# A change to a kernel

A Trainium2 kernel in raw Bass. Each change is traced through the code before it is run; then its result is given, and at the end why.

## The inputs

From the reference program:

~~~python
D_MODEL = 1024
BATCH = 1
SEQ = 512
DEPTH = 1
HEAD_DIM = 64
PLE_DIM = 256
RMS_EPS = 1e-6
DIL_HEADS = 8
DIL_PATTERNS = ((128, 1), (512, 4), (2048, 16))
DIL_BLOCK = 128
NSA_HEADS = 8
NSA_KV_HEADS = 2
CMP_BLOCK = 32
CMP_STRIDE = 16
CMP_HIDDEN = 256
SLC_BLOCK = 64
SLC_TOP_N = 16
SLC_FORCE = 1e9
WIN_SIZE = 512
WIN_BLOCK = 128
NSA_Q_CHUNK = 64
N_EXPERTS = 64
TOP_K = 8
N_GROUPS = 8
TOP_GROUPS = 4
EXPERT_HIDDEN = 256
SHARED_HIDDEN = 256
ROUTED_SCALE = 2.5
MOE_BLOCK = 256
A_WIDTH = DIL_HEADS * HEAD_DIM
B_WIDTH = NSA_HEADS * HEAD_DIM
KV_WIDTH = NSA_KV_HEADS * HEAD_DIM
IN_SIZES = (A_WIDTH, A_WIDTH, A_WIDTH, B_WIDTH, KV_WIDTH, KV_WIDTH, KV_WIDTH, KV_WIDTH, KV_WIDTH, KV_WIDTH, 3 * NSA_HEADS, D_MODEL, D_MODEL)
IN_COLS = sum(IN_SIZES)
kernel_name = "hybrid_dilated_nsa_moe_block"
~~~

The reference program's inputs, by name, type and shape:

~~~text
x: float32 [1, 512, 1024]
p: float32 [1, 1, 512, 256]
g_mix: float32 [1, 1024]
w_in: float32 [1, 1024, 4888]
cmp_pos_k: float32 [1, 32, 64]
cmp_w1_k: float32 [1, 2048, 256]
cmp_b1_k: float32 [1, 256]
cmp_w2_k: float32 [1, 256, 64]
cmp_pos_v: float32 [1, 32, 64]
cmp_w1_v: float32 [1, 2048, 256]
cmp_b1_v: float32 [1, 256]
cmp_w2_v: float32 [1, 256, 64]
w_branch_a: float32 [1, 512, 1024]
w_branch_b: float32 [1, 512, 1024]
w_out: float32 [1, 1024, 1024]
g_ffn: float32 [1, 1024]
w_router: float32 [1, 1024, 64]
router_bias: float32 [1, 64]
w_gate: float32 [1, 64, 1024, 256]
w_up: float32 [1, 64, 1024, 256]
w_down: float32 [1, 64, 256, 1024]
ws_gate: float32 [1, 1024, 256]
ws_up: float32 [1, 1024, 256]
ws_down: float32 [1, 256, 1024]
g_ple: float32 [1, 1024]
w_ple_gate: float32 [1, 1024, 1024]
w_ple: float32 [1, 256, 1024]
g_final: float32 [1024]
~~~

## The kernel

This version passes the check below. Parts that the changes do not touch are left out, as marked.

~~~python
from contextlib import ExitStack
import numpy as np
import concourse.bass as bass
from concourse import mybir
F32 = mybir.dt.float32
I32 = mybir.dt.int32
ALU = mybir.AluOpType
ACT = mybir.ActivationFunctionType
AX_X = mybir.AxisListType.X
P = 128
S = 512
D = 1024
NT = S // P
KD = D // P
DH = 64
NH = 8
PLE = 256
EPS = 1e-6
BIG = 1e30
WIDTH_A = NH * DH
COL_QA, COL_KA, COL_VA, COL_QB = 0, WIDTH_A, 2 * WIDTH_A, 3 * WIDTH_A
COL_KCR = 4 * WIDTH_A
COL_VCR, COL_KS, COL_VS, COL_KW, COL_VW, COL_GN = (COL_KCR + 128 * i for i in range(1, 7))
COL_GA = COL_GN + 3 * NH
COL_GB = COL_GA + D
CMP_STRIDE, CMP_BLOCK = 16, 32
NC = S // CMP_STRIDE - 1
NE = 64
NG = 8
EH = 256
CAP = 128
ROUTED_SCALE = 2.5
NOV = (S * 8 - NE) // CAP
NPAD = 2
# ... lines 35 to 74 left out
def build(nc, a, dbg=None):
# ... lines 76 to 78 left out
    xn2_d = nc.dram_tensor("xn2_rows", (S, D), F32, kind="Internal").ap()
    rows_d = nc.dram_tensor("expert_rows", (S * 8, D), F32, kind="Internal").ap()
    ctx = ExitStack()
    with ctx:
        def sb(name, shape, dt=F32):
            return ctx.enter_context(nc.sbuf_tensor("sb_" + name, shape, dt))
        def ps(name, shape, dt=F32):
            return ctx.enter_context(nc.psum_tensor(name, shape, dt))
        def sem(name):
            return ctx.enter_context(nc.semaphore(name))
        cst = sb("cst", [P, ncst])
        C = {k: cst[:, o:o + n] for k, (o, n) in place.items()}
        ident = C["ident"]
        h = sb("h", [P, NT, D])
        xnT = sb("xnT", [P, KD, S])
        y = sb("y", [P, NT, D])
        gateT = sb("gateT", [P, 2 * KD, S])
        r1 = sb("r1", [P, 6144])
        r2 = sb("r2", [P, 8192])
        r3 = sb("r3", [P, 8192])
        work = sb("work", [P, 7152])
        small = sb("small", [P, 448])
        bank = [ps(f"bank{i}", [P, 512]) for i in range(8)]
        def psv(i, *shape):
            n = int(np.prod(shape))
            v = bank[i][:, 0:n]
            if len(shape) == 2:
                return v.rearrange("p (a b) -> p a b", a=shape[0])
            return v
        def chunks(ap):
            return ap.rearrange("(k p) n -> p k n", p=P)
# ... lines 110 to 118 left out
        ms, rr = small[:, 96:100], small[:, 100:104]
        def load_norm_gain(eng, dst, src, s):
            eng.dma_start(dst, src.partition_broadcast(P)).then_inc(s, 16)
# ... lines 122 to 127 left out
            def _(sp):
                for t in range(NT):
                    sp.dma_start(h[:, t, :], a["x"][0, t * P:(t + 1) * P, :]).then_inc(s_x[t], 16)
                sp.dma_start(cst[:, :], a["cst"]).then_inc(s_cst, 16)
                sp.dma_start(gn_w, w_in[:, :, COL_GN:COL_GN + 24]).then_inc(s_gn, 16)
                for i, col in enumerate((COL_QA, COL_KA, COL_VA)):
                    sp.dma_start(wA[:, i], w_in[:, :, col:col + P]).then_inc(s_wA[i], 16)
                sp.dma_start(wfA, w_in[:, :, COL_GA:COL_GA + 256]).then_inc(s_wf, 16)
            @block.gpsimd
            def _(pool):
                load_norm_gain(pool, gbc, a["g_mix"][0], s_g)
                pool.wait_ge(s_cst, 16)
                for t in range(NT):
                    pool.wait_ge(s_ms, t + 1)
                    nc.gpsimd.tensor_tensor(rr[:, t:t + 1], ms[:, t:t + 1], C["nhalf"][:, 0:1], ALU.pow).then_inc(s_rr, 1)
            @block.vector
            def _(dve):
                for t in range(NT):
                    dve.wait_ge(s_x[t], 16)
                    norm_sums(dve, t, h[:, t, :], y[:, t, :], ms).then_inc(s_ms, 1)
                dve.wait_ge(s_g, 16)
                for t in range(NT):
                    dve.wait_ge(s_rr, t + 1)
                    nc.vector.scalar_tensor_tensor(out=y[:, t, :], in0=h[:, t, :], scalar=rr[:, t:t + 1], in1=gbc,
                                                   op0=ALU.mult, op1=ALU.mult).then_inc(s_xn, 1)
                for k in range(0, KD, 2):
                    dve.wait_ge(s_tp, k + 1)
                    nc.vector.tensor_copy(xnT[:, k, :], bank[k][:, :]).then_inc(s_tc, 1)
# ... lines 156 to 172 left out
            def _(act):
                for k in range(1, KD, 2):
                    act.wait_ge(s_tp, k + 1)
                    nc.scalar.copy(xnT[:, k, :], bank[k][:, :]).then_inc(s_ng, 1)
                act.wait_ge(s_nsa, 1)
                nc.scalar.activation(gates, psv(0, NT, 24), ACT.Sigmoid)
# ... lines 179 to 206 left out
        A = {n: sem("a_" + n) for n in names.split()}
        B = {n: sem("b_" + n) for n in names.split()}
# ... lines 209 to 215 left out
        BS, BT, BV, BJ, BF = (0, 1), 2, (3, 4), (5, 6), 7
# ... lines 217 to 386 left out
            def _(act):
                with act.Fori(0, 4) as it:
                    attend_act(act, unitsA, it, A, lambda u, w: rowsum[:, w:w + 1])
# ... lines 390 to 395 left out
            def _(sp):
                sp.wait_ge(B["projected"], 9)
                load_b_group(sp, w_in, wBk, wBq, wBv, 1, s_wB)
                sp.wait_ge(B["f_done"], 4)
                sp.dma_start(wfB, w_in[:, :, COL_GB + 512:COL_GB + 1024]).then_inc(s_wfB, 16)
                sp.wait_ge(B["projected"], 18)
                sp.dma_start(wo, chunks(a["w_out"][0])).then_inc(s_wo, 16)
                for i, n in enumerate("ab"):
                    sp.dma_start(wm[:, i], a["w_branch_" + n][0].rearrange("(k p) n -> p k n", p=P)).then_inc(s_wm, 16)
# ... lines 405 to 503 left out
            def _(act):
                with act.Fori(0, 2) as it:
                    for i in range(2):
                        act.wait_ge(s_hid, 2 * it + i + 1)
                        for c in range(2):
                            nc.scalar.activation(hTc[:, i, c, 0:NC], bank[BJ[1 - i]][:, c * 32:c * 32 + NC], ACT.Gelu_apprx_tanh,
                                                 bias=b1c[:, 2 * i + c:2 * i + c + 1]).then_inc(s_gelu, 1)
                    attend_act(act, unitsB, it, B, lambda u, w: rsum3[:, u["group"] % 2, u["br"]:u["br"] + 1])
        if "yb" in dbg:
            dump(nc, sem("d3"), dbg["yb"], y[:, :, 512:1024])
        mT = xnT
        yT = r1[:, 0:4096].rearrange("p (k n) -> p k n", k=KD)
        wsg = r1[:, 0:4096].rearrange("p (i k n) -> p i k n", i=2, k=KD)
        wsd = r1[:, 4096:6144].rearrange("p (c n) -> p c n", c=2)
        xn2T = gateT[:, 0:KD, :]
        wr = gateT[:, KD, 0:512].rearrange("p (k n) -> p k n", k=KD)
        rb = gateT[:, KD + 1, 0:NE]
        gbc2 = gateT[:, KD + 2:KD + 4, :].rearrange("p a b -> p (a b)")
        xpart = small[:, 96:104]
        NEP = NE + NPAD
        at = [0]
        def wk(n, *dims):
            v = work[:, at[0]:at[0] + n]
            at[0] += n
            if len(dims) == 2:
                return v.rearrange("p (a b) -> p a b", a=dims[0])
            if len(dims) == 3:
                return v.rearrange("p (a b c) -> p a b c", a=dims[0], b=dims[1])
            return v
        posm = wk(NEP * NT, NEP, NT)
        tokw = wk(NEP * NT * 3, NEP, NT, 3)
        wts = wk(NEP)
        dstf = wk(NEP)
        didx = wk(2).bitcast(I32)
        etab = wk(NOV).bitcast(I32)
        ntot = wk(1).bitcast(I32)
        q128 = wk(NOV)
        idx = wk(2).bitcast(I32)
        onehot = wk(NT * CAP, NT, CAP)
        xgT = wk(KD * CAP, KD, CAP)
        sg, hid = wk(EH), wk(EH)
        hT = wk(2 * CAP, 2, CAP)
        at_moe = at[0]
# ... lines 547 to 559 left out
        shid = y
        cn = "yt_done yt_dve yt_act sig merged_pe merged wo_done h_done ms rr xn stored xt_done xt_dve xt_act r_done sco mask pos_pe posd cnt_pe nov ov_pe gu_done silu hid hT_pe hT dn_done dn_out".split()
        M = {n: sem("m_" + n) for n in cn}
        s_ws, s_wr, s_g2, s_W = sem("s_ws"), sem("s_wr"), sem("s_g2"), [[sem(f"s_Wgu{b}"), sem(f"s_Wd{b}")] for b in range(2)]
        W = [r3[:, 0:6144], r2[:, 0:6144]]
        Wgu = [w[:, 0:4096].rearrange("p (i k n) -> p i k n", i=2, k=KD) for w in W]
        Wd = [w[:, 4096:6144].rearrange("p (c n) -> p c n", c=2) for w in W]
        xg = [r3[:, 6144 + b * D:6144 + (b + 1) * D] for b in range(2)]
        osb = [r2[:, 6144 + b * D:6144 + (b + 1) * D] for b in range(2)]
        def by_expert(name, par):
            if name == "w_down":
                v = a[name][0].rearrange("(e b) (p c) n -> e b p c n", b=2, c=2)
            else:
                v = a[name][0].rearrange("(e b) (p k) n -> e b p k n", b=2, k=KD)
            return v[:, par]
        def load_gu(sp, e2, par):
            for i, n in enumerate(("w_gate", "w_up")):
                sp.dma_start(Wgu[par][:, i], by_expert(n, par)[e2]).then_inc(s_W[par][0], 16)
        def load_d(sp, e2, par):
            sp.dma_start(Wd[par], by_expert("w_down", par)[e2]).then_inc(s_W[par][1], 16)
        with nc.Block() as block:
            @block.sync
            def _(sp):
                sp.wait_ge(M["merged"], KD)
                sp.dma_start(wr, chunks(a["w_router"][0])).then_inc(s_wr, 16)
                sp.dma_start(rb, a["router_bias"][0].partition_broadcast(P)).then_inc(s_wr, 16)
                sp.dma_start(gbc2, a["g_ffn"][0].partition_broadcast(P)).then_inc(s_g2, 16)
                for i, n in enumerate(("ws_gate", "ws_up")):
                    sp.dma_start(wsg[:, i], chunks(a[n][0])).then_inc(s_ws, 16)
                sp.dma_start(wsd, a["ws_down"][0].rearrange("(c p) n -> p c n", p=P)).then_inc(s_ws, 16)
                load_gu(sp, 0, 0)
                load_d(sp, 0, 0)
                for t in range(NT):
                    sp.wait_ge(M["xn"], t + 1)
                    sp.dma_start(xn2_d[t * P:(t + 1) * P, :], y[:, t, :]).then_inc(M["stored"], 16)
                sp.wait_ge(M["wo_done"], NT)
                load_gu(sp, 0, 1)
                load_d(sp, 0, 1)
                sp.wait_ge(M["stored"], 16 * NT)
            @block.gpsimd
            def _(pool):
                for t in range(NT):
                    pool.wait_ge(M["ms"], t + 1)
                    nc.gpsimd.tensor_tensor(xpart[:, 4 + t:5 + t], xpart[:, t:t + 1], C["nhalf"][:, 0:1], ALU.pow).then_inc(M["rr"], 1)
            @block.tensor
            def _(pe):
# ... lines 606 to 717 left out
            def _(dve):
# ... lines 719 to 740 left out
                    nc.vector.tensor_copy(xn2T[:, 0:4, t * P:(t + 1) * P], psv(4, 4, P)).then_inc(M["xt_dve"], 1)
# ... lines 742 to 838 left out
                for t in range(NT):
                    dve.wait_ge(M["silu"], t + 1)
                    nc.vector.tensor_tensor(shid[:, t, 0:EH], shid[:, t, 256:512], bank[t][:, EH:2 * EH], ALU.mult).then_inc(M["hid"], 1)
                for t in range(NT):
                    dve.wait_ge(M["dn_done"], t + 1)
                    for i in range(2):
                        hh = h[:, t, i * 512:(i + 1) * 512]
                        nc.vector.tensor_tensor(hh, hh, bank[5 + i if t % 2 == 0 else i][:, :], ALU.add).then_inc(M["dn_out"], 1)
        if "h1" in dbg:
            dump(nc, sem("d4"), dbg["h1"], h[:, :, :])
        if "wts" in dbg:
            dump(nc, sem("d5"), dbg["wts"], tokw[:, 0:NE])
        xg_f = [sem(f"s_xg{b}") for b in range(2)]
        stored = [sem(f"s_stored{b}") for b in range(2)]
        row_free = sem("s_row_free")
        dn = "oh list idx xt_pe xt_dve xt_act gu silu hid hT_pe hT dn o_dve o_act".split()
        E = {n: sem("e_" + n) for n in dn}
        BL, BX, BH, BT2, BO = 0, (1, 2), 3, 4, (5, 6)
        NIT = NE // 2
        wgp = gateT[:, 0:2 * KD, :].rearrange("p (k i) n -> p k (i n)", k=KD)
        wpl = work[:, 5104:7152].rearrange("p (c n) -> p c n", c=2)
        s_tail, s_xz, s_tick2, s_tick3 = sem("s_tail"), sem("s_xz"), sem("s_tick2"), sem("s_tick3")
        def list_products(pe, e, s):
            for t in range(NT):
                last = nc.tensor.matmul(bank[BL][:, 0:3], onehot[:, t, :], tokw[:, e, t, :], start=t == 0, stop=t == NT - 1)
            last.then_inc(s["list"], 1)
        def gathered_transposes(pe, half, src, s):
            rows = src.rearrange("q (p k) -> q k p", k=KD)
            for k in range(4 * half, 4 * half + 4):
                last = nc.tensor.transpose(bank[BX[half]][:, (k % 4) * P:(k % 4 + 1) * P], rows[:, k, :], ident)
            last.then_inc(s["xt_pe"], 1)
        def up_products(pe, wgu, s):
            for k in range(KD):
                last = nc.tensor.matmul(bank[BH][:, :], xgT[:, k, :], wgu[:, :, k, :], start=k == 0, stop=k == KD - 1)
            last.then_inc(s["gu"], 1)
        def hidden_transposes(pe, s):
            rows = hid.rearrange("q (p c) -> q c p", c=2)
            for c in range(2):
                last = nc.tensor.transpose(bank[BT2][:, c * P:(c + 1) * P], rows[:, c, :], ident)
            last.then_inc(s["hT_pe"], 1)
        def down_products(pe, wd, s):
            for i in range(2):
                for c in range(2):
                    last = nc.tensor.matmul(bank[BO[i]][:, :], hT[:, c, :], wd[:, c, i * 512:(i + 1) * 512],
                                            start=c == 0, stop=c == 1)
            last.then_inc(s["dn"], 1)
        with nc.Block() as block:
            @block.sync
            def _(sp):
                sp.dma_start(wgp, chunks(a["w_ple_gate"][0])).then_inc(s_tail, 16)
                with sp.Fori(1, NIT) as it:
                    for b in range(2):
                        sp.wait_ge(E["gu"], 2 * it + b - 1)
                        sp.sem_inc(s_tick3, 1)
                        load_gu(sp, it, b)
                        sp.wait_ge(E["dn"], 2 * it + b - 1)
                        sp.sem_inc(s_tick3, 1)
                        load_d(sp, it, b)
            @block.gpsimd
            def _(pool):
                def gather(b):
                    pool.indirect_dma_start(out=xg[b], out_offset=None, in_=xn2_d,
                                            in_offset=bass.IndirectOffsetOnAxis(ap=idx[:, b:b + 1], axis=0),
                                            bounds_check=S - 1, oob_is_err=False).then_inc(xg_f[b], 16)
                def scatter(b):
                    pool.indirect_dma_start(out=rows_d, out_offset=bass.IndirectOffsetOnAxis(ap=didx[:, b:b + 1], axis=0),
                                            in_=osb[b], in_offset=None, bounds_check=8 * S - 1, oob_is_err=False).then_inc(stored[b], 16)
                for b in range(2):
                    pool.sem_inc(row_free, 1)
                    nc.gpsimd.memset(xg[b], 0.0).then_inc(s_xz, 1)
                pool.wait_ge(s_xz, 2)
                for b in range(2):
                    pool.wait_ge(E["idx"], b + 1)
                    gather(b)
                with pool.Fori(0, NIT) as it:
                    for b in range(2):
                        pool.wait_ge(E["idx"], 2 * it + b + 3)
                        pool.sem_inc(s_tick2, 1)
                        gather(b)
                        pool.wait_ge(E["o_dve"], 2 * it + b + 2)
                        pool.wait_ge(E["o_act"], 2 * it + b + 2)
                        pool.sem_inc(s_tick2, 1)
                        scatter(b)
                        pool.wait_ge(stored[b], 16 * it + 16)
                        pool.sem_inc(row_free, 1)
                for b in range(2):
                    pool.wait_ge(xg_f[b], 16 * (NIT + 1))
            @block.tensor
            def _(pe):
                for b in range(2):
                    pe.wait_ge(E["oh"], b + 1)
                    list_products(pe, b, E)
                pe.wait_ge(xg_f[0], 16)
                gathered_transposes(pe, 0, xg[0], E)
                gathered_transposes(pe, 1, xg[0], E)
                with pe.Fori(0, NIT) as it:
                    for b in range(2):
                        n = 2 * it + b
                        pe.wait_ge(E["xt_dve"], n + 1)
                        pe.wait_ge(E["xt_act"], n + 1)
                        pe.wait_ge(s_W[b][0], 32 * it + 32)
                        up_products(pe, Wgu[b], E)
                        pe.wait_ge(xg_f[1 - b], 16 * it + 16 + 16 * b)
                        gathered_transposes(pe, 0, xg[1 - b], E)
                        pe.wait_ge(E["hid"], n + 1)
                        hidden_transposes(pe, E)
                        gathered_transposes(pe, 1, xg[1 - b], E)
                        pe.wait_ge(E["oh"], n + 3)
                        list_products(pe, n + 2, E)
                        pe.wait_ge(E["hT"], n + 1)
                        pe.wait_ge(s_W[b][1], 16 * it + 16)
                        pe.wait_ge(E["o_dve"], n + 1)
                        pe.wait_ge(E["o_act"], n + 1)
                        down_products(pe, Wd[b], E)
            @block.vector
            def _(dve):
                def one_hot(e):
                    nc.vector.tensor_tensor(onehot, C["slot"].unsqueeze(1).to_broadcast([P, NT, CAP]),
                                            posm[:, e, :].unsqueeze(2).to_broadcast([P, NT, CAP]), ALU.is_equal).then_inc(E["oh"], 1)
                def take_list(b, e, n):
                    dve.wait_ge(E["list"], n)
                    nc.vector.tensor_scalar(idx[:, b:b + 1], bank[BL][:, 0:1], float(S), None, ALU.add).then_inc(E["idx"], 1)
                    nc.vector.tensor_copy(wts[:, bass.ds(e, 1)], bank[BL][:, 1:2])
                    nc.vector.tensor_scalar(dstf[:, bass.ds(e, 1)], bank[BL][:, 2:3], float(8 * S), None, ALU.add)
                dve.sem_inc(E["o_dve"], 1)
                for b in range(2):
                    one_hot(b)
                    take_list(b, b, b + 1)
                dve.wait_ge(E["xt_pe"], 1)
                nc.vector.tensor_copy(xgT[:, 0:4, :], psv(BX[0], 4, P)).then_inc(E["xt_dve"], 1)
                with dve.Fori(0, NIT) as it:
                    for b in range(2):
                        n = 2 * it + b
                        one_hot(n + 2)
                        dve.wait_ge(E["xt_pe"], 2 * n + 3)
                        nc.vector.tensor_copy(xgT[:, 0:4, :], psv(BX[0], 4, P)).then_inc(E["xt_dve"], 1)
                        dve.wait_ge(E["silu"], n + 1)
                        nc.vector.tensor_tensor(hid, sg, bank[BH][:, EH:2 * EH], ALU.mult).then_inc(E["hid"], 1)
                        take_list(b, n + 2, n + 3)
                        dve.wait_ge(E["dn"], n + 1)
                        dve.wait_ge(row_free, n + 1)
                        nc.vector.tensor_copy(didx[:, b:b + 1], dstf[:, bass.ds(n, 1)])
                        nc.vector.tensor_scalar(osb[b][:, 0:512], bank[BO[0]][:, :], wts[:, bass.ds(n, 1)], None, ALU.mult).then_inc(E["o_dve"], 1)
            @block.scalar
            def _(act):
                act.sem_inc(E["o_act"], 1)
                act.wait_ge(E["xt_pe"], 2)
                nc.scalar.copy(xgT[:, 4:8, :], psv(BX[1], 4, P)).then_inc(E["xt_act"], 1)
                with act.Fori(0, NIT) as it:
                    for b in range(2):
                        n = 2 * it + b
                        act.wait_ge(E["gu"], n + 1)
                        nc.scalar.activation(sg, bank[BH][:, 0:EH], ACT.Silu).then_inc(E["silu"], 1)
                        act.wait_ge(E["hT_pe"], n + 1)
                        nc.scalar.copy(hT, psv(BT2, 2, P)).then_inc(E["hT"], 1)
                        act.wait_ge(E["xt_pe"], 2 * n + 4)
                        nc.scalar.copy(xgT[:, 4:8, :], psv(BX[1], 4, P)).then_inc(E["xt_act"], 1)
                        act.wait_ge(E["dn"], n + 1)
                        act.wait_ge(row_free, n + 1)
                        nc.scalar.activation(osb[b][:, 512:1024], bank[BO[1]][:, :], ACT.Copy, scale=wts[:, bass.ds(n, 1)]).then_inc(E["o_act"], 1)
        V = {n: sem("v_" + n) for n in dn + ["xg", "stored", "gate_up", "down", "slotq"]}
        slotq, w_v = sg[:, 0:CAP], sg[:, CAP:CAP + 1]
        with nc.Block() as block:
            @block.sync
            def _(sp):
                more = sp.value_load(ntot[0:1, 0:1], min_val=0, max_val=NOV)
                with sp.If(more > 0):
                    with sp.Fori(0, more) as j:
                        e = sp.value_load(etab[0:1, bass.ds(j, 1)], min_val=0, max_val=NE - 1)
                        for i, n in enumerate(("w_gate", "w_up")):
                            sp.dma_start(Wgu[0][:, i], a[n][0].rearrange("e (p k) n -> e p k n", k=KD)[e]).then_inc(V["gate_up"], 16)
                        sp.dma_start(Wd[0], a["w_down"][0].rearrange("e (p c) n -> e p c n", c=2)[e]).then_inc(V["down"], 16)
                        sp.wait_ge(V["stored"], 16 * j + 16)
                        sp.sem_inc(s_tick3, 1)
            @block.gpsimd
            def _(pool):
                more = pool.value_load(ntot[0:1, 0:1], min_val=0, max_val=NOV)
                with pool.If(more > 0):
                    with pool.Fori(0, more) as j:
                        pool.wait_ge(V["idx"], j + 1)
                        pool.sem_inc(s_tick2, 1)
                        pool.indirect_dma_start(out=xg[0], out_offset=None, in_=xn2_d,
                                                in_offset=bass.IndirectOffsetOnAxis(ap=idx[:, 0:1], axis=0),
                                                bounds_check=S - 1, oob_is_err=False).then_inc(V["xg"], 16)
                        pool.wait_ge(V["o_act"], j + 1)
                        pool.sem_inc(s_tick2, 1)
                        pool.indirect_dma_start(out=rows_d, out_offset=bass.IndirectOffsetOnAxis(ap=didx[:, 0:1], axis=0),
                                                in_=osb[0], in_offset=None, bounds_check=8 * S - 1, oob_is_err=False).then_inc(V["stored"], 16)
                        pool.wait_ge(V["stored"], 16 * j + 16)
            @block.tensor
            def _(pe):
                more = pe.value_load(ntot[0:1, 0:1], min_val=0, max_val=NOV)
                with pe.If(more > 0):
                    with pe.Fori(0, more) as j:
                        e = pe.value_load(etab[0:1, bass.ds(j, 1)], min_val=0, max_val=NE - 1)
                        pe.wait_ge(V["oh"], j + 1)
                        list_products(pe, e, V)
                        pe.wait_ge(V["xg"], 16 * j + 16)
                        gathered_transposes(pe, 0, xg[0], V)
                        gathered_transposes(pe, 1, xg[0], V)
                        pe.wait_ge(V["xt_dve"], j + 1)
                        pe.wait_ge(V["gate_up"], 32 * j + 32)
                        up_products(pe, Wgu[0], V)
                        pe.wait_ge(V["hid"], j + 1)
                        hidden_transposes(pe, V)
                        pe.wait_ge(V["hT"], j + 1)
                        pe.wait_ge(V["down"], 16 * j + 16)
                        down_products(pe, Wd[0], V)
                        pe.wait_ge(V["o_act"], j + 1)
            @block.vector
            def _(dve):
                more = dve.value_load(ntot[0:1, 0:1], min_val=0, max_val=NOV)
                with dve.If(more > 0):
                    with dve.Fori(0, more) as j:
# ... lines 1053 to 1058 left out
                        nc.vector.tensor_scalar(idx[:, 0:1], bank[BL][:, 0:1], float(S), None, ALU.add).then_inc(V["idx"], 1)
# ... lines 1060 to 1066 left out
                        nc.vector.tensor_tensor(hid, hid, bank[BH][:, EH:2 * EH], ALU.mult).then_inc(V["hid"], 1)
                        dve.wait_ge(V["hT_pe"], j + 1)
                        nc.vector.tensor_copy(hT, psv(BT2, 2, P)).then_inc(V["hT"], 1)
                        dve.wait_ge(V["dn"], j + 1)
                        for half in range(2):
                            last = nc.vector.tensor_scalar(osb[0][:, 512 * half:512 * half + 512], bank[BO[half]][:, :], w_v, None, ALU.mult)
                        last.then_inc(V["o_act"], 1)
                        dve.wait_ge(V["stored"], 16 * j + 16)
            @block.scalar
            def _(act):
                more = act.value_load(ntot[0:1, 0:1], min_val=0, max_val=NOV)
                with act.If(more > 0):
                    with act.Fori(0, more) as j:
                        act.wait_ge(V["gu"], j + 1)
                        nc.scalar.activation(hid, bank[BH][:, 0:EH], ACT.Silu).then_inc(V["silu"], 1)
                        act.wait_ge(V["hid"], j + 1)
        prow = r1[:, 0:1024].rearrange("p (t n) -> p t n", t=NT)
        pTt = r1[:, 1024:2048].rearrange("p (c n) -> p c n", c=2)
        gple, gfin = r1[:, 2048:3072], r1[:, 3072:4096]
        xn3, sigt = r1[:, 4096:5120], r1[:, 5120:6144]
        rows8 = [r2[:, 0:8192].rearrange("p (j n) -> p j n", j=8), r3[:, 0:8192].rearrange("p (j n) -> p j n", j=8)]
        xn3T = xnT[:, :, 0:2 * P].rearrange("p k (b n) -> p b k n", b=2)
        tn = "p_tp p_tc emb_pe emb ms rr xn xt_pe xt gate_pe sig gated ms2 rr2 out junk".split()
        T = {n: sem("t_" + n) for n in tn}
        s_rows = [sem(f"t_rows{t}") for t in range(NT)]
        s_p, s_gp, s_wpl, s_out = sem("s_p"), sem("s_gp"), sem("s_wpl"), sem("s_out")
        part = small[:, 96:112]
        with nc.Block() as block:
            @block.sync
            def _(sp):
                sp.dma_start(prow, a["p"][0, 0].rearrange("(t p) n -> p t n", p=P)).then_inc(s_p, 16)
                sp.dma_start(wpl, a["w_ple"][0].rearrange("(c p) n -> p c n", p=P)).then_inc(s_wpl, 16)
                sp.dma_start(gple, a["g_ple"][0].partition_broadcast(P)).then_inc(s_gp, 16)
                sp.dma_start(gfin, a["g_final"].partition_broadcast(P)).then_inc(s_gp, 16)
                for t in range(NT):
                    if t >= 2:
                        sp.wait_ge(T["ms"], t - 1)
                    sp.dma_start(rows8[t % 2], rows_d[t * 8 * P:(t + 1) * 8 * P, :].rearrange("(p j) n -> p j n", j=8)).then_inc(s_rows[t], 16)
                for t in range(NT):
                    sp.wait_ge(T["out"], t + 1)
                    sp.dma_start(a["out"][0, t * P:(t + 1) * P, :], h[:, t, :]).then_inc(s_out, 16)
                sp.wait_ge(s_out, 16 * NT)
            @block.gpsimd
            def _(pool):
                for t in range(NT):
                    for n, (m, r) in enumerate((("ms", "rr"), ("ms2", "rr2"))):
                        if n == 1 and t == 0:
                            continue
                        tt = t - n
                        pool.wait_ge(T[m], tt + 1)
                        nc.gpsimd.tensor_tensor(part[:, 8 * n + 4 + tt:8 * n + 5 + tt], part[:, 8 * n + tt:8 * n + tt + 1],
                                                C["nhalf"][:, 0:1], ALU.pow).then_inc(T[r], 1)
                pool.wait_ge(T["ms2"], NT)
                nc.gpsimd.tensor_tensor(part[:, 15:16], part[:, 11:12], C["nhalf"][:, 0:1], ALU.pow).then_inc(T["rr2"], 1)
# ... lines 1121 to 1175 left out
                        nc.vector.tensor_tensor(y[:, t, cols], y[:, t, cols], sigt[:, cols], ALU.mult).then_inc(T["gated"], 1)
# ... lines 1177 to 1209 left out
def dump(nc, s, dst, src):
    with nc.Block() as block:
        @block.sync
        def _(sp):
            sp.dma_start(dst, src).then_inc(s, 16)
            sp.wait_ge(s, 16)
_INS = ["x", "p", "g_mix", "w_in", "cmp_pos_k", "cmp_w1_k", "cmp_b1_k", "cmp_w2_k", "cmp_pos_v", "cmp_w1_v", "cmp_b1_v",
        "cmp_w2_v", "w_branch_a", "w_branch_b", "w_out", "g_ffn", "w_router", "router_bias", "w_gate", "w_up", "w_down",
        "ws_gate", "ws_up", "ws_down", "g_ple", "w_ple_gate", "w_ple", "g_final"]
def kernel(**inputs):
# ... lines 1220 to 1224 left out
    a = {n[3:]: nc.dram_tensor(n, v.shape, mybir.dt.from_np(v.dtype), kind="ExternalInput").ap() for n, v in arrays.items()}
    a["out"] = nc.dram_tensor("out_0", (1, S, D), F32, kind="ExternalOutput").ap()
# ... lines 1227 to 1230 left out
~~~

## The check

Each version is built for the chip and then run in the instruction-level simulator with its race detector on. The run must end, and the outputs must be finite and agree with the reference within bounds. A version can fail by a data race, a semaphore race, a deadlock, NaN or inf, wrong values, a read of memory that it has not written, or a refusal by the build. The simulator fills memory that was never written with NaN and refuses most reads of bytes that still belong to an earlier tile.

## Change 1, to the kernel above

~~~diff
--- before.py
+++ after.py
@@ -90,14 +90,16 @@
         C = {k: cst[:, o:o + n] for k, (o, n) in place.items()}
         ident = C["ident"]
         h = sb("h", [P, NT, D])
-        xnT = sb("xnT", [P, KD, S])
         y = sb("y", [P, NT, D])
         gateT = sb("gateT", [P, 2 * KD, S])
         r1 = sb("r1", [P, 6144])
-        r2 = sb("r2", [P, 8192])
-        r3 = sb("r3", [P, 8192])
         work = sb("work", [P, 7152])
         small = sb("small", [P, 448])
+        front = ExitStack()
+        ctx.enter_context(front)
+        xnT = front.enter_context(nc.sbuf_tensor("sb_xnT", [P, KD, S], F32))
+        r2 = front.enter_context(nc.sbuf_tensor("sb_r2", [P, 8192], F32))
+        r3 = front.enter_context(nc.sbuf_tensor("sb_r3", [P, 8192], F32))
         bank = [ps(f"bank{i}", [P, 512]) for i in range(8)]
         def psv(i, *shape):
             n = int(np.prod(shape))
@@ -513,8 +515,8 @@
             dump(nc, sem("d3"), dbg["yb"], y[:, :, 512:1024])
         mT = xnT
         yT = r1[:, 0:4096].rearrange("p (k n) -> p k n", k=KD)
-        wsg = r1[:, 0:4096].rearrange("p (i k n) -> p i k n", i=2, k=KD)
-        wsd = r1[:, 4096:6144].rearrange("p (c n) -> p c n", c=2)
+        wsg = r3[:, 0:4096].rearrange("p (i k n) -> p i k n", i=2, k=KD)
+        wsd = r3[:, 4096:6144].rearrange("p (c n) -> p c n", c=2)
         xn2T = gateT[:, 0:KD, :]
         wr = gateT[:, KD, 0:512].rearrange("p (k n) -> p k n", k=KD)
         rb = gateT[:, KD + 1, 0:NE]
@@ -540,7 +542,6 @@
         q128 = wk(NOV)
         idx = wk(2).bitcast(I32)
         onehot = wk(NT * CAP, NT, CAP)
-        xgT = wk(KD * CAP, KD, CAP)
         sg, hid = wk(EH), wk(EH)
         hT = wk(2 * CAP, 2, CAP)
         at_moe = at[0]
@@ -560,23 +561,14 @@
         shid = y
         cn = "yt_done yt_dve yt_act sig merged_pe merged wo_done h_done ms rr xn stored xt_done xt_dve xt_act r_done sco mask pos_pe posd cnt_pe nov ov_pe gu_done silu hid hT_pe hT dn_done dn_out".split()
         M = {n: sem("m_" + n) for n in cn}
-        s_ws, s_wr, s_g2, s_W = sem("s_ws"), sem("s_wr"), sem("s_g2"), [[sem(f"s_Wgu{b}"), sem(f"s_Wd{b}")] for b in range(2)]
-        W = [r3[:, 0:6144], r2[:, 0:6144]]
-        Wgu = [w[:, 0:4096].rearrange("p (i k n) -> p i k n", i=2, k=KD) for w in W]
-        Wd = [w[:, 4096:6144].rearrange("p (c n) -> p c n", c=2) for w in W]
-        xg = [r3[:, 6144 + b * D:6144 + (b + 1) * D] for b in range(2)]
-        osb = [r2[:, 6144 + b * D:6144 + (b + 1) * D] for b in range(2)]
-        def by_expert(name, par):
-            if name == "w_down":
-                v = a[name][0].rearrange("(e b) (p c) n -> e b p c n", b=2, c=2)
-            else:
-                v = a[name][0].rearrange("(e b) (p k) n -> e b p k n", b=2, k=KD)
-            return v[:, par]
-        def load_gu(sp, e2, par):
-            for i, n in enumerate(("w_gate", "w_up")):
-                sp.dma_start(Wgu[par][:, i], by_expert(n, par)[e2]).then_inc(s_W[par][0], 16)
-        def load_d(sp, e2, par):
-            sp.dma_start(Wd[par], by_expert("w_down", par)[e2]).then_inc(s_W[par][1], 16)
+        s_ws, s_wr, s_g2 = sem("s_ws"), sem("s_wr"), sem("s_g2")
+        s_raw, s_wd = [sem("s_raw_gate"), sem("s_raw_up")], [sem("s_wd0"), sem("s_wd1")]
+        raw = r1[:, 0:4096].rearrange("p (i n) -> p i n", i=2)
+        xg = [r1[:, 4096 + b * D:4096 + (b + 1) * D] for b in range(2)]
+        Wd = [y[:, 2 * b:2 * b + 2, :] for b in range(2)]
+        def load_gu(sp, e, i):
+            w = a[("w_gate", "w_up")[i]][0].rearrange("e (p k) n -> e p (k n)", k=KD)
+            sp.dma_start(raw[:, i, :], w[e]).then_inc(s_raw[i], 16)
         with nc.Block() as block:
             @block.sync
             def _(sp):
@@ -588,13 +580,10 @@
                     sp.dma_start(wsg[:, i], chunks(a[n][0])).then_inc(s_ws, 16)
                 sp.dma_start(wsd, a["ws_down"][0].rearrange("(c p) n -> p c n", p=P)).then_inc(s_ws, 16)
                 load_gu(sp, 0, 0)
-                load_d(sp, 0, 0)
+                load_gu(sp, 0, 1)
                 for t in range(NT):
                     sp.wait_ge(M["xn"], t + 1)
                     sp.dma_start(xn2_d[t * P:(t + 1) * P, :], y[:, t, :]).then_inc(M["stored"], 16)
-                sp.wait_ge(M["wo_done"], NT)
-                load_gu(sp, 0, 1)
-                load_d(sp, 0, 1)
                 sp.wait_ge(M["stored"], 16 * NT)
             @block.gpsimd
             def _(pool):
@@ -848,16 +837,32 @@
             dump(nc, sem("d4"), dbg["h1"], h[:, :, :])
         if "wts" in dbg:
             dump(nc, sem("d5"), dbg["wts"], tokw[:, 0:NE])
+        front.close()
+        F32R = mybir.dt.float32r
+        back = ExitStack()
+        ctx.enter_context(back)
+        w_hl = back.enter_context(nc.sbuf_tensor("sb_w_hl", [P, 2, 2, 4096], F32R))
+        xgT_hl = back.enter_context(nc.sbuf_tensor("sb_xgT_hl", [P, 2, KD, CAP], F32R))
+        osb_t = back.enter_context(nc.sbuf_tensor("sb_rows_out", [P, 2, D], F32))
+        osb = [osb_t[:, b, :] for b in range(2)]
         xg_f = [sem(f"s_xg{b}") for b in range(2)]
         stored = [sem(f"s_stored{b}") for b in range(2)]
         row_free = sem("s_row_free")
-        dn = "oh list idx xt_pe xt_dve xt_act gu silu hid hT_pe hT dn o_dve o_act".split()
+        dn = "oh list idx xt_pe xt_hi xt_lo hi lo gu silu hid hT_pe hT dn o_dve o_act".split()
         E = {n: sem("e_" + n) for n in dn}
         BL, BX, BH, BT2, BO = 0, (1, 2), 3, 4, (5, 6)
-        NIT = NE // 2
         wgp = gateT[:, 0:2 * KD, :].rearrange("p (k i) n -> p k (i n)", k=KD)
         wpl = work[:, 5104:7152].rearrange("p (c n) -> p c n", c=2)
         s_tail, s_xz, s_tick2, s_tick3 = sem("s_tail"), sem("s_xz"), sem("s_tick2"), sem("s_tick3")
+        def load_down(sp, e, b):
+            w = a["w_down"][0].rearrange("e (p c) n -> e p c n", c=2)
+            sp.dma_start(Wd[b], w[e]).then_inc(s_wd[b], 16)
+        def run(eng, step):
+            step(0, 0, 0, first=True)
+            with eng.Fori(0, NE // 2 - 1) as it:
+                step(it * 2 + 1, 1, it)
+                step(it * 2 + 2, 0, it + 1)
+            step(NE - 1, 1, NE // 2 - 1, final=True)
         def list_products(pe, e, s):
             for t in range(NT):
                 last = nc.tensor.matmul(bank[BL][:, 0:3], onehot[:, t, :], tokw[:, e, t, :], start=t == 0, stop=t == NT - 1)
@@ -867,10 +872,14 @@
             for k in range(4 * half, 4 * half + 4):
                 last = nc.tensor.transpose(bank[BX[half]][:, (k % 4) * P:(k % 4 + 1) * P], rows[:, k, :], ident)
             last.then_inc(s["xt_pe"], 1)
-        def up_products(pe, wgu, s):
+        def split_up_products(pe, b):
+            w = w_hl[:, b].rearrange("p z (i k n) -> p z i k n", i=2, k=KD)
+            n = 0
             for k in range(KD):
-                last = nc.tensor.matmul(bank[BH][:, :], xgT[:, k, :], wgu[:, :, k, :], start=k == 0, stop=k == KD - 1)
-            last.then_inc(s["gu"], 1)
+                for zx, zw in ((0, 0), (0, 1), (1, 0)):
+                    last = nc.tensor.matmul(bank[BH][:, :], xgT_hl[:, zx, k, :], w[:, zw, :, k, :], start=n == 0, stop=n == 3 * KD - 1)
+                    n += 1
+            last.then_inc(E["gu"], 1)
         def hidden_transposes(pe, s):
             rows = hid.rearrange("q (p c) -> q c p", c=2)
             for c in range(2):
@@ -885,24 +894,36 @@
         with nc.Block() as block:
             @block.sync
             def _(sp):
+                load_down(sp, 0, 0)
+                for i in range(2):
+                    sp.wait_ge(E["lo"], i + 1)
+                    load_gu(sp, 1, i)
+                load_down(sp, 1, 1)
                 sp.dma_start(wgp, chunks(a["w_ple_gate"][0])).then_inc(s_tail, 16)
-                with sp.Fori(1, NIT) as it:
+                with sp.Fori(1, NE // 2) as it:
                     for b in range(2):
-                        sp.wait_ge(E["gu"], 2 * it + b - 1)
+                        e = it * 2 + b
+                        for i in range(2):
+                            sp.wait_ge(E["lo"], 2 * (it * 2 + b) + i - 1)
+                            sp.sem_inc(s_tick3, 1)
+                            load_gu(sp, e, i)
+                        sp.wait_ge(E["dn"], it * 2 + b - 1)
                         sp.sem_inc(s_tick3, 1)
-                        load_gu(sp, it, b)
-                        sp.wait_ge(E["dn"], 2 * it + b - 1)
-                        sp.sem_inc(s_tick3, 1)
-                        load_d(sp, it, b)
+                        load_down(sp, e, b)
             @block.gpsimd
             def _(pool):
                 def gather(b):
                     pool.indirect_dma_start(out=xg[b], out_offset=None, in_=xn2_d,
                                             in_offset=bass.IndirectOffsetOnAxis(ap=idx[:, b:b + 1], axis=0),
                                             bounds_check=S - 1, oob_is_err=False).then_inc(xg_f[b], 16)
-                def scatter(b):
+                def scatter(e, b, it):
+                    pool.wait_ge(E["o_dve"], e + 2)
+                    pool.wait_ge(E["o_act"], e + 2)
+                    pool.sem_inc(s_tick2, 1)
                     pool.indirect_dma_start(out=rows_d, out_offset=bass.IndirectOffsetOnAxis(ap=didx[:, b:b + 1], axis=0),
                                             in_=osb[b], in_offset=None, bounds_check=8 * S - 1, oob_is_err=False).then_inc(stored[b], 16)
+                    pool.wait_ge(stored[b], 16 * it + 16)
+                    pool.sem_inc(row_free, 1)
                 for b in range(2):
                     pool.sem_inc(row_free, 1)
                     nc.gpsimd.memset(xg[b], 0.0).then_inc(s_xz, 1)
@@ -910,94 +931,128 @@
                 for b in range(2):
                     pool.wait_ge(E["idx"], b + 1)
                     gather(b)
-                with pool.Fori(0, NIT) as it:
-                    for b in range(2):
-                        pool.wait_ge(E["idx"], 2 * it + b + 3)
+                def step(e, b, it, first=False, final=False):
+                    if not final:
+                        pool.wait_ge(E["idx"], e + 3)
                         pool.sem_inc(s_tick2, 1)
                         gather(b)
-                        pool.wait_ge(E["o_dve"], 2 * it + b + 2)
-                        pool.wait_ge(E["o_act"], 2 * it + b + 2)
-                        pool.sem_inc(s_tick2, 1)
-                        scatter(b)
-                        pool.wait_ge(stored[b], 16 * it + 16)
-                        pool.sem_inc(row_free, 1)
-                for b in range(2):
-                    pool.wait_ge(xg_f[b], 16 * (NIT + 1))
+                    if not first:
+                        scatter(e - 1, 1 - b, it if b else it - 1)
+                run(pool, step)
+                scatter(NE - 1, 1, NE // 2 - 1)
+                pool.wait_ge(xg_f[0], 16 * (NE // 2 + 1))
             @block.tensor
             def _(pe):
+                def move_rows(n_gathered, b):
+                    pe.wait_ge(xg_f[b], n_gathered)
+                    gathered_transposes(pe, 0, xg[b], E)
+                    gathered_transposes(pe, 1, xg[b], E)
+                def down(e, b, it):
+                    pe.wait_ge(E["hT"], e + 1)
+                    pe.wait_ge(s_wd[b], 16 * it + 16)
+                    pe.wait_ge(E["o_dve"], e + 1)
+                    pe.wait_ge(E["o_act"], e + 1)
+                    down_products(pe, Wd[b], E)
                 for b in range(2):
                     pe.wait_ge(E["oh"], b + 1)
                     list_products(pe, b, E)
-                pe.wait_ge(xg_f[0], 16)
-                gathered_transposes(pe, 0, xg[0], E)
-                gathered_transposes(pe, 1, xg[0], E)
-                with pe.Fori(0, NIT) as it:
-                    for b in range(2):
-                        n = 2 * it + b
-                        pe.wait_ge(E["xt_dve"], n + 1)
-                        pe.wait_ge(E["xt_act"], n + 1)
-                        pe.wait_ge(s_W[b][0], 32 * it + 32)
-                        up_products(pe, Wgu[b], E)
-                        pe.wait_ge(xg_f[1 - b], 16 * it + 16 + 16 * b)
-                        gathered_transposes(pe, 0, xg[1 - b], E)
-                        pe.wait_ge(E["hid"], n + 1)
-                        hidden_transposes(pe, E)
-                        gathered_transposes(pe, 1, xg[1 - b], E)
-                        pe.wait_ge(E["oh"], n + 3)
-                        list_products(pe, n + 2, E)
-                        pe.wait_ge(E["hT"], n + 1)
-                        pe.wait_ge(s_W[b][1], 16 * it + 16)
-                        pe.wait_ge(E["o_dve"], n + 1)
-                        pe.wait_ge(E["o_act"], n + 1)
-                        down_products(pe, Wd[b], E)
+                move_rows(16, 0)
+                def step(e, b, it, first=False, final=False):
+                    pe.wait_ge(E["xt_lo"], 2 * e + 2)
+                    pe.wait_ge(E["lo"], 2 * e + 2)
+                    split_up_products(pe, b)
+                    if not final:
+                        move_rows(16 * it + 16 + 16 * b, 1 - b)
+                        pe.wait_ge(E["oh"], e + 3)
+                        list_products(pe, e + 2, E)
+                    if not first:
+                        down(e - 1, 1 - b, it if b else it - 1)
+                    pe.wait_ge(E["hid"], e + 1)
+                    hidden_transposes(pe, E)
+                run(pe, step)
+                down(NE - 1, 1, NE // 2 - 1)
             @block.vector
             def _(dve):
                 def one_hot(e):
                     nc.vector.tensor_tensor(onehot, C["slot"].unsqueeze(1).to_broadcast([P, NT, CAP]),
                                             posm[:, e, :].unsqueeze(2).to_broadcast([P, NT, CAP]), ALU.is_equal).then_inc(E["oh"], 1)
-                def take_list(b, e, n):
-                    dve.wait_ge(E["list"], n)
+                def take_list(e, b):
+                    dve.wait_ge(E["list"], e + 1)
                     nc.vector.tensor_scalar(idx[:, b:b + 1], bank[BL][:, 0:1], float(S), None, ALU.add).then_inc(E["idx"], 1)
                     nc.vector.tensor_copy(wts[:, bass.ds(e, 1)], bank[BL][:, 1:2])
                     nc.vector.tensor_scalar(dstf[:, bass.ds(e, 1)], bank[BL][:, 2:3], float(8 * S), None, ALU.add)
+                def rest_of_weights(e, b):
+                    for i in range(2):
+                        dve.wait_ge(E["hi"], 2 * e + i + 1)
+                        cols = slice(2048 * i, 2048 * i + 2048)
+                        nc.vector.tensor_tensor(w_hl[:, b, 1, cols], raw[:, i, :], w_hl[:, b, 0, cols].bitcast(F32),
+                                                ALU.subtract).then_inc(E["lo"], 1)
+                def rest_of_rows(e):
+                    for half in range(2):
+                        dve.wait_ge(E["xt_hi"], 2 * e + half + 1)
+                        ks = slice(4 * half, 4 * half + 4)
+                        nc.vector.tensor_tensor(xgT_hl[:, 1, ks, :], psv(BX[half], 4, P), xgT_hl[:, 0, ks, :].bitcast(F32),
+                                                ALU.subtract).then_inc(E["xt_lo"], 1)
+                def rows_out(e, b):
+                    dve.wait_ge(E["dn"], e + 1)
+                    dve.wait_ge(row_free, e + 1)
+                    nc.vector.tensor_copy(didx[:, b:b + 1], dstf[:, bass.ds(e, 1)])
+                    nc.vector.tensor_scalar(osb[b][:, 0:512], bank[BO[0]][:, :], wts[:, bass.ds(e, 1)], None, ALU.mult).then_inc(E["o_dve"], 1)
                 dve.sem_inc(E["o_dve"], 1)
                 for b in range(2):
                     one_hot(b)
-                    take_list(b, b, b + 1)
-                dve.wait_ge(E["xt_pe"], 1)
-                nc.vector.tensor_copy(xgT[:, 0:4, :], psv(BX[0], 4, P)).then_inc(E["xt_dve"], 1)
-                with dve.Fori(0, NIT) as it:
-                    for b in range(2):
-                        n = 2 * it + b
-                        one_hot(n + 2)
-                        dve.wait_ge(E["xt_pe"], 2 * n + 3)
-                        nc.vector.tensor_copy(xgT[:, 0:4, :], psv(BX[0], 4, P)).then_inc(E["xt_dve"], 1)
-                        dve.wait_ge(E["silu"], n + 1)
-                        nc.vector.tensor_tensor(hid, sg, bank[BH][:, EH:2 * EH], ALU.mult).then_inc(E["hid"], 1)
-                        take_list(b, n + 2, n + 3)
-                        dve.wait_ge(E["dn"], n + 1)
-                        dve.wait_ge(row_free, n + 1)
-                        nc.vector.tensor_copy(didx[:, b:b + 1], dstf[:, bass.ds(n, 1)])
-                        nc.vector.tensor_scalar(osb[b][:, 0:512], bank[BO[0]][:, :], wts[:, bass.ds(n, 1)], None, ALU.mult).then_inc(E["o_dve"], 1)
+                    take_list(b, b)
+                rest_of_weights(0, 0)
+                rest_of_rows(0)
+                def step(e, b, it, first=False, final=False):
+                    if not final:
+                        one_hot(e + 2)
+                        rest_of_weights(e + 1, 1 - b)
+                        rest_of_rows(e + 1)
+                    dve.wait_ge(E["silu"], e + 1)
+                    nc.vector.tensor_tensor(hid, sg, bank[BH][:, EH:2 * EH], ALU.mult).then_inc(E["hid"], 1)
+                    if not final:
+                        take_list(e + 2, b)
+                    if not first:
+                        rows_out(e - 1, 1 - b)
+                run(dve, step)
+                rows_out(NE - 1, 1)
             @block.scalar
             def _(act):
+                def round_weights(e, b, it):
+                    for i in range(2):
+                        act.wait_ge(s_raw[i], 16 * e + 16)
+                        nc.scalar.copy(w_hl[:, b, 0, 2048 * i:2048 * i + 2048], raw[:, i, :]).then_inc(E["hi"], 1)
+                def round_rows(e):
+                    for half in range(2):
+                        act.wait_ge(E["xt_pe"], 2 * e + half + 1)
+                        nc.scalar.copy(xgT_hl[:, 0, 4 * half:4 * half + 4, :], psv(BX[half], 4, P)).then_inc(E["xt_hi"], 1)
+                def rows_out(e, b):
+                    act.wait_ge(E["dn"], e + 1)
+                    act.wait_ge(row_free, e + 1)
+                    nc.scalar.activation(osb[b][:, 512:1024], bank[BO[1]][:, :], ACT.Copy, scale=wts[:, bass.ds(e, 1)]).then_inc(E["o_act"], 1)
                 act.sem_inc(E["o_act"], 1)
-                act.wait_ge(E["xt_pe"], 2)
-                nc.scalar.copy(xgT[:, 4:8, :], psv(BX[1], 4, P)).then_inc(E["xt_act"], 1)
-                with act.Fori(0, NIT) as it:
-                    for b in range(2):
-                        n = 2 * it + b
-                        act.wait_ge(E["gu"], n + 1)
-                        nc.scalar.activation(sg, bank[BH][:, 0:EH], ACT.Silu).then_inc(E["silu"], 1)
-                        act.wait_ge(E["hT_pe"], n + 1)
-                        nc.scalar.copy(hT, psv(BT2, 2, P)).then_inc(E["hT"], 1)
-                        act.wait_ge(E["xt_pe"], 2 * n + 4)
-                        nc.scalar.copy(xgT[:, 4:8, :], psv(BX[1], 4, P)).then_inc(E["xt_act"], 1)
-                        act.wait_ge(E["dn"], n + 1)
-                        act.wait_ge(row_free, n + 1)
-                        nc.scalar.activation(osb[b][:, 512:1024], bank[BO[1]][:, :], ACT.Copy, scale=wts[:, bass.ds(n, 1)]).then_inc(E["o_act"], 1)
-        V = {n: sem("v_" + n) for n in dn + ["xg", "stored", "gate_up", "down", "slotq"]}
+                round_weights(0, 0, 0)
+                round_rows(0)
+                def step(e, b, it, first=False, final=False):
+                    if not final:
+                        if not first:
+                            act.wait_ge(E["gu"], e)
+                        round_weights(e + 1, 1 - b, it)
+                    act.wait_ge(E["gu"], e + 1)
+                    nc.scalar.activation(sg, bank[BH][:, 0:EH], ACT.Silu).then_inc(E["silu"], 1)
+                    if not final:
+                        round_rows(e + 1)
+                    if not first:
+                        rows_out(e - 1, 1 - b)
+                    act.wait_ge(E["hT_pe"], e + 1)
+                    nc.scalar.copy(hT, psv(BT2, 2, P)).then_inc(E["hT"], 1)
+                run(act, step)
+                rows_out(NE - 1, 1)
+        V = {n: sem("v_" + n) for n in "oh list idx xg xt_pe xt_dve gate_up gu silu hid hT_pe hT down dn o_act stored".split()}
         slotq, w_v = sg[:, 0:CAP], sg[:, CAP:CAP + 1]
+        xgT = osb_t[:, 1, :].rearrange("p (k n) -> p k n", k=KD)
+        wgu = raw.rearrange("p i (k n) -> p i k n", k=KD)
         with nc.Block() as block:
             @block.sync
             def _(sp):
@@ -1006,7 +1061,7 @@
                     with sp.Fori(0, more) as j:
                         e = sp.value_load(etab[0:1, bass.ds(j, 1)], min_val=0, max_val=NE - 1)
                         for i, n in enumerate(("w_gate", "w_up")):
-                            sp.dma_start(Wgu[0][:, i], a[n][0].rearrange("e (p k) n -> e p k n", k=KD)[e]).then_inc(V["gate_up"], 16)
+                            sp.dma_start(raw[:, i, :], a[n][0].rearrange("e (p k) n -> e p (k n)", k=KD)[e]).then_inc(V["gate_up"], 16)
                         sp.dma_start(Wd[0], a["w_down"][0].rearrange("e (p c) n -> e p c n", c=2)[e]).then_inc(V["down"], 16)
                         sp.wait_ge(V["stored"], 16 * j + 16)
                         sp.sem_inc(s_tick3, 1)
@@ -1038,7 +1093,9 @@
                         gathered_transposes(pe, 1, xg[0], V)
                         pe.wait_ge(V["xt_dve"], j + 1)
                         pe.wait_ge(V["gate_up"], 32 * j + 32)
-                        up_products(pe, Wgu[0], V)
+                        for k in range(KD):
+                            last = nc.tensor.matmul(bank[BH][:, :], xgT[:, k, :], wgu[:, :, k, :], start=k == 0, stop=k == KD - 1)
+                        last.then_inc(V["gu"], 1)
                         pe.wait_ge(V["hid"], j + 1)
                         hidden_transposes(pe, V)
                         pe.wait_ge(V["hT"], j + 1)
@@ -1080,13 +1137,17 @@
                         act.wait_ge(V["gu"], j + 1)
                         nc.scalar.activation(hid, bank[BH][:, 0:EH], ACT.Silu).then_inc(V["silu"], 1)
                         act.wait_ge(V["hid"], j + 1)
+        back.close()
+        xnT = sb("xn3T", [P, KD, 2 * P])
+        r2 = sb("rows_even", [P, 8192])
+        r3 = sb("rows_odd", [P, 8192])
         prow = r1[:, 0:1024].rearrange("p (t n) -> p t n", t=NT)
         pTt = r1[:, 1024:2048].rearrange("p (c n) -> p c n", c=2)
         gple, gfin = r1[:, 2048:3072], r1[:, 3072:4096]
         xn3, sigt = r1[:, 4096:5120], r1[:, 5120:6144]
         rows8 = [r2[:, 0:8192].rearrange("p (j n) -> p j n", j=8), r3[:, 0:8192].rearrange("p (j n) -> p j n", j=8)]
-        xn3T = xnT[:, :, 0:2 * P].rearrange("p k (b n) -> p b k n", b=2)
-        tn = "p_tp p_tc emb_pe emb ms rr xn xt_pe xt gate_pe sig gated ms2 rr2 out junk".split()
+        xn3T = xnT[:, :, :].rearrange("p k (b n) -> p b k n", b=2)
+        tn = "p_tp p_tc emb_pe emb ms rr xn xt_pe xt gate_pe sig gated ms2 rr2 out".split()
         T = {n: sem("t_" + n) for n in tn}
         s_rows = [sem(f"t_rows{t}") for t in range(NT)]
         s_p, s_gp, s_wpl, s_out = sem("s_p"), sem("s_gp"), sem("s_wpl"), sem("s_out")
~~~

### Trace

1. Hunks in order.
 - Allocation: `xnT`, `r2`, `r3` move into `front`, entered last.
 - Shared expert: `wsg`, `wsd` move from `r1` to `r3`.
 - `xgT` leaves `work`.
 - Expert buffers: `raw` = `r1[0:4096]`, `xg` = `r1[4096:6144]`, `Wd` = `y`; new `s_raw`, `s_wd`.
 - Router block: both halves of expert 0 go to `raw`; the loads after `wo_done` go.
 - `front.close()`; new `w_hl`, `xgT_hl`, `osb_t`.
 - Expert block: rounded part plus remainder, three products, down product one step late; new counters `hi`, `lo`, `xt_hi`, `xt_lo`.
 - Overflow block: `xgT` in `osb_t[:,1]`, `wgu` from `raw`, a shorter list `V`.
 - Tail: `back.close()`, new `xnT`, `r2`, `r3`; "junk" dropped.

2. Space. `front` holds 4096 + 8192 + 8192 = 20480 floats per partition. `back` holds 16384 + 2048 + 2048 = 20480. The tail holds 2048 + 16384 = 18432. The peak does not grow. `front` is entered after every other printed SBUF tensor, so closing it releases the top. Lines 110 to 118 are left out and could hold another allocation; nothing printed shows one.

3. Do the moved shared weights land on live bytes? The router block loads them after `sp.wait_ge(M["merged"], KD)`, the point at which the old code loaded `W[0] = r3[:, 0:6144]`. The new footprint in `r3` is the same 6144 floats. `raw` occupies `r1[0:4096]`, where `wsg` was loaded after the same wait. `r2`, the only one held until `wo_done`, now gets no load. `xg` is first written by the memset in the next block. No overlap with live data.

4. `Wd` in `y`. `load_down(sp, 0, 0)` is issued in the expert block, after the router block in which `shid` and the row stores used `y`; `sp.wait_ge(M["stored"], 16 * NT)` ends the stores there. The overflow block uses only `Wd[0]`.

5. `raw` and its counters. Expert 0: `s_raw[i]` = 16, ACT copies to `w_hl[:, 0, 0]`, `hi` = 1, 2; DVE waits `2 * e + i + 1` = 1, 2 and raises `lo`. SP waits `lo` >= 1, 2 before loading expert 1, so both readers are done. Expert 2, half 0 waits 2*2+0-1 = 3, which is expert 1's half 0; expert 63, half 1 waits 126, expert 62's half 1. ACT waits 16e+16: 32 for expert 1, 1024 for expert 63. Only one load per `s_raw[i]` is in flight, so the DMA warning about intermediate counts does not apply.

6. `w_hl` reuse. At step e ACT does `act.wait_ge(E["gu"], e)` and then writes expert e+1 into the buffer of e-1; `gu` = e means the products of e-1 completed. DVE writes the remainder after `hi`, hence later still. PE waits `lo` >= 2e+2: both halves. Step 0 needs no wait, as buffer 1 is fresh.

7. `xgT_hl` and banks 1, 2. `round_rows(e + 1)` follows the wait `gu` >= e+1 in ACT, so `split_up_products` of e has read it. The bank is read first by ACT, then by DVE after `xt_hi`; the two never read one bank together, which matters since the Trainium skill's PSUM page counts read against read as a collision. PE rewrites banks 1, 2 for e+1 only after its own wait `xt_lo` >= 2e+2, when DVE has read e's rows.

8. Bank 3, `sg`, `hid`. `up(e+1)` comes after `pe.wait_ge(E["hid"], e + 1)` in step e, so both readers of bank 3 are done. `silu(e+1)` waits `gu` >= e+2, therefore after `hid(e)` read `sg`. `hid(e+1)` waits `silu`, which waits on `up(e+1)`, issued after `hidden_transposes(e)`; the TensorE page says matmuls complete in program order.

9. Could `hT` or bank 4 be overwritten early? PE step e runs `down(e-1)`, which waits `hT` >= e, then `hidden_transposes(e)`. So bank 4 was copied out, and ACT's next write to `hT` waits `hT_pe` >= e+1, after `down(e-1)` read it. Banks 5, 6: `down(e)` waits `o_dve`, `o_act` >= e+1, that is the seed plus experts 0..e-1. Ordered.

10. Down weights. Expert 2 waits `dn` >= 1, expert 63 waits 62; both are the last user of that buffer. PE waits: `down(0, 0, 0)` 16; at step 2, b=0, it=1, `down(1, 1, 0)` 16; at step 3, `down(2, 0, 1)` 32; at the end `down(63, 1, 31)` 512. All equal the number of loads.

11. Gathers. Step 0 moves expert 1 at `xg_f[1]` >= 16; step 1 expert 2 at `xg_f[0]` >= 32; step 62 (it=31) expert 63 at 512. Buffer 0 receives experts 0, 2, .., 64: 33 gathers, and the final wait is 16*33. Buffer 1 has 32, the last one waited for by PE. Pool's gather for e+2 waits `idx` >= e+3, which follows `list_products(e + 2)`, issued after `move_rows` of e+1 and hence of e. The list reaches row 64 of `posm`, within NE + 2.

12. Scatters. `scatter(e - 1)` waits counts of e+1: seed plus e results. `row_free` starts at 2; `rows_out(2)` needs 3, after scatter 0, which protects `osb[0]` and `didx[:, 0]`. `stored` values: expert 0 16, expert 1 16 (it-1 = 0), expert 63 512.

13. Is there a cycle in the new order? DVE step e asks for `hi` of e+1; ACT produces it after `gu` >= e; SP loaded it after `lo` of e and `dn` >= e-1, which PE gives in step e-1. DVE then asks for `xt_hi` of e+1, which ACT gives after `silu(e)`, needing only `up(e)`, whose inputs came in DVE step e-1. `take_list(e+2)` needs a list whose `oh` was raised at the top of the step. `rows_out(e-1)` needs `down(e-1)`, which PE reaches before waiting on `hid(e)`. ACT reaches `hT(e)` after `rows_out(e-1)`; PE needs it only in step e+1. Steps 0 and 63 drop matching parts on all engines, so the chain advances.

14. The onehot buffer and bank 0. `one_hot(e + 2)` follows `take_list(e + 1)`, which waited for the list that read `onehot`. `list(e+3)` waits `oh` >= e+4, raised after DVE took list e+2 out of bank 0.

15. Operand legality. `w_hl` and `xgT_hl` are float32r on both sides of the matmul; the moving view has 2 x 256 = 512 columns, one bank. ACT and DVE write float32r in SBUF; the subtraction has at most one PSUM input. The `start` flag is set once, at n = 0, over 24 products. The hi·hi, hi·lo, lo·hi sum drops only lo·lo, so values stay near fp32.

16. Overflow and tail. `osb_t[:, 1]` is free after `stored[1]` >= 512; the scatter there reads `osb[0]`. `wgu` matches `raw`'s (i, k, n) layout. Whether DVE's left-out overflow lines name `V["slotq"]`, or the tail `T["junk"]`, cannot be read; printed uses all exist. The tail's `xn3T` has 256 columns per k, its whole new tensor.

17. Weighing. No fault follows from the printed lines. The riskiest new access is the refill of the single `raw` buffer, closed by `sp.wait_ge(E["lo"], 2 * (it * 2 + b) + i - 1)`. The remaining doubts are unseen names and float32r acceptance by the builder. The forecast is a pass.

Verdict before the run: it passes the check (chance of passing: 82 in 100).

### Result

The version passed the check.

## Why change 1 passed

A near version read memory that it had not written, or went out of bounds:

~~~text
RuntimeError: Attempt to read data for sbuf tensor sb_rows_out (id: 18) accessed memory that's potentially conflicting with
  - sb_r3 (line 102, 
~~~

From that version to this one:

~~~diff
--- before.py
+++ after.py
@@ -918,6 +918,6 @@
                                             bounds_check=S - 1, oob_is_err=False).then_inc(xg_f[b], 16)
                 def scatter(e, b, it):
-                    pool.wait_ge(E["o_dve"], e + 1)
-                    pool.wait_ge(E["o_act"], e + 1)
+                    pool.wait_ge(E["o_dve"], e + 2)
+                    pool.wait_ge(E["o_act"], e + 2)
                     pool.sem_inc(s_tick2, 1)
                     pool.indirect_dma_start(out=rows_d, out_offset=bass.IndirectOffsetOnAxis(ap=didx[:, b:b + 1], axis=0),
~~~

The easiest place to break is the Pool wait before each row scatter. `o_dve` and `o_act` are both seeded with one `sem_inc`, so a value of e + 1 proves results only for experts 0 to e - 1. Expert e's rows are in `osb[b]` only at e + 2, which is what `pool.wait_ge(E["o_dve"], e + 2)` and its `o_act` twin ask for.

The near version asked for e + 1. For e = 0 the seeds alone meet that. Pool reaches `scatter(0)` in step 1 after `idx` >= 4, and that value does not cover the write either: DVE raises `idx` in `take_list(3)` before its `rows_out(0)`, and PE issues `list_products(3)` before `down(0)`. The scatter therefore could read `osb[0]` unwritten. That buffer is `sb_rows_out`, allocated after `front.close()` in space released by `front`. The message reports a read of `sb_rows_out` conflicting with `sb_r3`; the reader is likely the scatter of expert 0. `didx[:, 0:1]`, written in the same DVE `rows_out`, was equally unprotected.

The old kernel had the same margin: its Pool waits were `2 * it + b + 2`. The deciding rule, that a seeded counter needs one more, comes from the code; the message shows the consequence. A chip run was not run.

The trace in hindsight. The forecast was right. Step 12 decided it: `scatter(e - 1)` waits for e + 1, "seed plus e results", which is exactly the margin the near version lost. Step 17 named the `raw` refill as riskiest, while the near fault lay at the scatter wait, which step 12 had already closed. The pass settles the doubts about left-out `V` and `T` names, the builder's acceptance of float32r operands and the allocation in the left-out lines. Step 15's "values stay near fp32" rested on an assumed rounding; the run shows only that values stay within the check's bounds.

To carry over. When an output scatter is moved to a later step and waits on counters seeded with one increment, count the seed: the wait for expert e must be e + 2. Check it for e = 0, where the seed alone can satisfy a smaller value.
